# A change to a kernel

A Trainium2 kernel in raw Bass for eight cores. Each change is traced through the code before it is run; then its result is given, and at the end why.

## The inputs

From the reference program:

~~~python
D_MODEL = 1024
BATCH = 4
SEQ = 4096
DEPTH = 1
D_PLE = 256
D_MIX = 2 * D_MODEL
D_SSM = D_MIX // 2
D_CONF = D_MIX - D_SSM
SSM_HEAD_DIM = 64
SSM_HEADS = D_SSM // SSM_HEAD_DIM
SSM_GROUPS = 2
SSM_HPG = SSM_HEADS // SSM_GROUPS
SSM_STATE = 128
SSM_CONV_K = 4
CHUNK = 128
CONF_K = 31
LN_EPS = 1e-5
RMS_EPS = 1e-5
COLS = (D_SSM,
        D_SSM,
        SSM_GROUPS * SSM_STATE,
        SSM_GROUPS * SSM_STATE,
        SSM_HEADS,
        2 * D_CONF,
        D_CONF)
D_IN_PROJ = sum(COLS)
SPLITS = tuple(int(s) for s in np.cumsum(COLS)[:-1])
DEEPNORM_ALPHA = (2.0 * DEPTH) ** 0.25
DEEPNORM_BETA = (8.0 * DEPTH) ** -0.25
def setup_inputs(seed: int = 0) -> dict:
    key = jax.random.key(seed)
    ks = jax.random.split(key, 26)
    nrm = jax.random.normal
    f32 = jnp.float32
    x = nrm(ks[0], (BATCH, SEQ, D_MODEL), f32)
    p = nrm(ks[1], (DEPTH, BATCH, SEQ, D_PLE), f32)
    ln_emb_g = 1.0 + 0.02 * nrm(ks[2], (D_MODEL,), f32)
    ln_emb_b = 0.02 * nrm(ks[3], (D_MODEL,), f32)
    w_in = nrm(ks[4], (DEPTH, D_MODEL, D_IN_PROJ), f32) * D_MODEL ** -0.5
    d_xbc = D_SSM + 2 * SSM_GROUPS * SSM_STATE
    ssm_conv_w = nrm(ks[5], (DEPTH, SSM_CONV_K, d_xbc), f32) * SSM_CONV_K ** -0.5
    ssm_conv_b = 0.02 * nrm(ks[6], (DEPTH, d_xbc), f32)
    dt0 = jnp.exp(jax.random.uniform(ks[7], (DEPTH, SSM_HEADS), f32, np.log(1e-3), np.log(1e-1)))
    dt_bias = dt0 + jnp.log(-jnp.expm1(-dt0))
    a_log = jnp.log(jax.random.uniform(ks[8], (DEPTH, SSM_HEADS), f32, 1.0, 16.0))
    d_skip = 1.0 + 0.1 * nrm(ks[9], (DEPTH, SSM_HEADS), f32)
    ssm_norm_g = 1.0 + 0.02 * nrm(ks[10], (DEPTH, D_SSM), f32)
    b_glu = 0.02 * nrm(ks[11], (DEPTH, 2 * D_CONF), f32)
    conf_conv_w = nrm(ks[12], (DEPTH, CONF_K, D_CONF), f32) * CONF_K ** -0.5
    conf_conv_b = 0.02 * nrm(ks[13], (DEPTH, D_CONF), f32)
    conf_ln_g = 1.0 + 0.02 * nrm(ks[14], (DEPTH, D_CONF), f32)
    conf_ln_b = 0.02 * nrm(ks[15], (DEPTH, D_CONF), f32)
    w_out = nrm(ks[16], (DEPTH, D_MIX, D_MODEL), f32) * (DEEPNORM_BETA * (2.0 / (D_MIX + D_MODEL)) ** 0.5)
    b_out = 0.02 * nrm(ks[17], (DEPTH, D_MODEL), f32)
    ln1_g = 1.0 + 0.02 * nrm(ks[18], (DEPTH, D_MODEL), f32)
    ln1_b = 0.02 * nrm(ks[19], (DEPTH, D_MODEL), f32)
    w_ple_gate = nrm(ks[20], (DEPTH, D_MODEL, D_MODEL), f32) * D_MODEL ** -0.5
    w_ple_proj = nrm(ks[21], (DEPTH, D_PLE, D_MODEL), f32) * (DEEPNORM_BETA * (2.0 / (D_PLE + D_MODEL)) ** 0.5)
    ln2_g = 1.0 + 0.02 * nrm(ks[22], (DEPTH, D_MODEL), f32)
    ln2_b = 0.02 * nrm(ks[23], (DEPTH, D_MODEL), f32)
    return {"x": x, "p": p, "ln_emb_g": ln_emb_g, "ln_emb_b": ln_emb_b, "w_in": w_in,
            "ssm_conv_w": ssm_conv_w, "ssm_conv_b": ssm_conv_b, "dt_bias": dt_bias,
            "a_log": a_log, "d_skip": d_skip, "ssm_norm_g": ssm_norm_g, "b_glu": b_glu,
            "conf_conv_w": conf_conv_w, "conf_conv_b": conf_conv_b, "conf_ln_g": conf_ln_g,
            "conf_ln_b": conf_ln_b, "w_out": w_out, "b_out": b_out, "ln1_g": ln1_g,
            "ln1_b": ln1_b, "w_ple_gate": w_ple_gate, "w_ple_proj": w_ple_proj,
            "ln2_g": ln2_g, "ln2_b": ln2_b}
~~~

## The kernel

This version passes the check below. Parts that the changes do not touch are left out, as marked.

~~~python
import numpy as np
from contextlib import ExitStack
import concourse.bass as bass
import concourse.mybir as mybir
from concourse.bass_utils import run_bass_kernel_spmd
F32 = mybir.dt.float32
BF16 = mybir.dt.bfloat16
I32 = mybir.dt.int32
AF = mybir.ActivationFunctionType
ALU = mybir.AluOpType
D_MODEL = 1024
SEQ = 4096
# ... lines 13 to 19 left out
NCH = 16
# ... lines 21 to 25 left out
        self.sem = sem
        self.n = 0
    def mark(self, ins):
        ins.then_inc(self.sem, 1)
        self.n += 1
    def wait(self, eng):
        if self.n > 0:
            eng.wait_ge(self.sem, self.n)
# ... lines 34 to 38 left out
        tk.mark(e.tensor_tensor(out=tb[:, 0:n], in0=y[:, 0:n], in1=y[:, 0:n], op=ALU.mult))
        tk.wait(e)
        tk.mark(e.tensor_tensor(out=tb[:, 0:n], in0=tb[:, 0:n], in1=ve[:, 0:n], op=ALU.mult))
        tk.wait(e)
        tk.mark(e.tensor_scalar(out=tb[:, 0:n], in0=tb[:, 0:n], scalar1=-0.5, scalar2=1.5, op0=ALU.mult, op1=ALU.add))
# ... lines 44 to 51 left out
        tk.mark(e.tensor_tensor(out=tb[:, 0:n], in0=y[:, 0:n], in1=y[:, 0:n], op=ALU.mult))
        tk.wait(e)
        tk.mark(e.scalar_tensor_tensor(out=tb[:, 0:n], in0=tb[:, 0:n], scalar=-0.5, in1=ve[:, 0:n], op0=ALU.mult, op1=ALU.mult))
# ... lines 55 to 63 left out
    sems.append(nc.alloc_semaphore(name=name))
# ... lines 65 to 68 left out
def sb(nc, st, name, shape, dt, side=None):
    if side is None:
        return st.enter_context(nc.sbuf_tensor(name if name.endswith("_s") else name + "_s", list(shape), dt))
    return st.enter_context(nc.sbuf_tensor(name if name.endswith("_s") else name + "_s", list(shape), dt, side=side))
def hilo_rows(e, tk, dst, f1, hf, c0, n):
    tk.mark(e.tensor_copy(out=dst[0:1, c0:c0 + n], in_=f1[0:1, 0:n]))
    tk.mark(e.tensor_copy(out=dst[32:33, c0:c0 + n], in_=f1[32:33, 0:n]))
    tk.wait(e)
    tk.mark(e.tensor_copy(out=hf[32:33, 0:n], in_=dst[32:33, c0:c0 + n]))
    tk.wait(e)
    return e.tensor_tensor(out=dst[32:33, c0:c0 + n], in0=f1[32:33, 0:n], in1=hf[32:33, 0:n], op=ALU.subtract)
def phase_ssd(nc, g):
    st = ExitStack()
# ... lines 82 to 85 left out
    diag4 = sb(nc, st, "diag4", [128, 12, 4, 128], BF16)
# ... lines 87 to 112 left out
    S = sb(nc, st, "S", [128, 1024], F32)
# ... lines 114 to 126 left out
    T3, t3f, t3r = sb(nc, st, "T3", [64, 3, 128], BF16), sb(nc, st, "t3f", [64, 128], F32), sb(nc, st, "t3r", [64, 128], F32)
# ... lines 128 to 133 stand in the diff
    wx_ld, wb_ld, wc_ld, wdt_ld, wz_ld = [N(f"wx_ld{j}") for j in range(4)], N("wb_ld"), N("wc_ld"), N("wdt_ld"), N("wz_ld")
    ident, konst, dg4, dDk, rk, abc_ok, dh_ok = N("ident"), N("konst"), N("dg4"), N("dDk"), N("rk"), N("abc_ok"), N("dh_ok")
    st_ok, rs_ok, xn_ok, lnT, hT_ok, hal_cp = N("st_ok"), N("rs_ok"), N("xn_ok"), N("lnT"), N("hT_ok"), N("hal_cp")
    pj, raw_ok, conv, xc_ok, zd, gz_ok = N("pj"), N("raw_ok"), N("conv"), N("xc_ok"), N("zd"), N("gz_ok")
    dtr, v_ok, e_ok, adt_ok, cum, exi_ok, ex_ok = N("dtr"), N("v_ok"), N("e_ok"), N("adt_ok"), N("cum"), N("exi_ok"), N("ex_ok")
    dec_ok, wpre_ok, chl, chl_ok = N("dec_ok"), N("wpre_ok"), N("chl"), N("chl_ok")
    t3_ok, t3_st, L_ld, R_ld = N("t3_ok"), N("t3_st"), N("L_ld"), [N("R_ld0"), N("R_ld1")]
    xT, bT, xdt_ok, xdd_ok, btm_ok, cbm_ok = N("xT"), N("bT"), N("xdt_ok"), N("xdd_ok"), N("btm_ok"), N("cbm_ok")
    seg, lq_ok, mt_ok, yoff, yo_ev, yd, yt_ok = N("seg"), N("lq_ok"), N("mt_ok"), N("yoff"), N("yo_ev"), N("yd"), N("yt_ok")
# ... lines 143 to 148 stand in the diff
    def n0(q):
        return 10 * q if q <= 4 else 40 + 12 * (q - 4)
# ... lines 151 to 156 left out
    def XC(q):
# ... lines 158 to 163 stand in the diff
        return ap.unsqueeze(2).to_broadcast([128, ap.shape[1], n])
    def sp(e):
# ... lines 166 to 187 left out
        def store_ys(c):
# ... lines 189 to 194 stand in the diff
            load_x(i)
# ... lines 196 to 198 left out
        for s in range(5, 9):
            for h in range(2):
                c0 = 4 * (s - 1) + 2 * h
# ... lines 202 to 210 stand in the diff
                    load_R(c0 + 3)
        store_ys(30)
# ... lines 213 to 218 stand in the diff
        tkp.mark(e.affine_select(out=g.identf[:, :], in_=g.identf[:, :], pattern=[[-1, 128]], compare_op=ALU.not_equal,
                                 fill=1.0, base=0, channel_multiplier=1))
        for j in range(4):
            e.dma_start(out=Wx[:, :, j * 256:(j + 1) * 256],
                        in_=g.w_in[:, j * 256:(j + 1) * 256].rearrange("(k p) n -> p k n", p=128)).then_inc(wx_ld[j], 16)
        e.dma_start(out=Wbc[:, :, 0:256], in_=g.w_in[:, 2048:2304].rearrange("(k p) n -> p k n", p=128)).then_inc(wb_ld, 16)
        e.dma_start(out=Wdt[:, :, :], in_=g.w_in[:, 2560:2576].rearrange("(k p) n -> p k n", p=128)).then_inc(wdt_ld, 16)
# ... lines 226 to 281 left out
        e.tensor_scalar(out=NEGM[:, :, :], in0=U[:, :].unsqueeze(1).to_broadcast([128, 4, 128]), scalar1=30000.0, scalar2=-30000.0,
                        op0=ALU.mult, op1=ALU.add).then_inc(rk, 1)
        for j in range(2):
# ... lines 285 to 293 left out
# ... lines 294 to 299 stand in the diff
                for t_, d_ in ((g.bga, g.bga_d), (g.bgb, g.bgb_d)):
                    e.dma_start(out=t_[:, :], in_=d_[:, :]).then_inc(g.tap_ld, 16)
                d32 = dfm32[:, :]
                tkp.mark(e.tensor_tensor(out=d32, in0=g.identf[:, 0:32], in1=g.identf[:, 32:64], op=ALU.add))
# ... lines 304 to 306 left out
                tkp.mark(e.tensor_tensor(out=d32, in0=d32, in1=g.identf[:, 96:128], op=ALU.add))
                tkp.wait(e)
                e.tensor_scalar_mul(out=g.d32x[:, :, :], in0=d32.unsqueeze(2).to_broadcast([128, 32, 4]), scalar1=0.5).then_inc(g.d32_ok, 1)
# ... lines 310 to 323 stand in the diff
# ... lines 324 to 328 left out
                    if c >= 18:
# ... lines 330 to 335 stand in the diff
# ... lines 336 to 339 left out
                    if cs[1] == 31:
                        continue
                    e.wait_ge(yt_ok, 2 * (mi + 1))
# ... lines 343 to 348 stand in the diff
                y = rms[pr % 2]
                e.wait_ge(ss_ok, 4 * (pr + 1))
                tkp.mark(e.tensor_scalar(out=rve[:, :], in0=ss[pr % 2][:, :], scalar1=1.0 / 512.0, scalar2=RMS_EPS,
                                         op0=ALU.mult, op1=ALU.add))
# ... lines 353 to 357 left out
                for a, c in enumerate(cs):
                    if c >= 18:
                        e.wait_ge(ynT, c - 17)
                    for gg in range(2):
                        ins = e.tensor_scalar_mul(out=yn[c % 2][:, gg * 512:(gg + 1) * 512],
# ... lines 363 to 368 stand in the diff
# ... lines 369 to 521 left out
        def yd_add(c):
            mi = c - 16
            for gg in range(2):
# ... lines 525 to 527 left out
                e.tensor_tensor(out=yt[c % 2][:, sl], in0=yt[c % 2][:, sl], in1=g.PS[6 + gg][:, :],
                                op=ALU.add).then_inc(yt_ok, 1)
        def s_add(c):
            mi = c - 16
            e.wait_ge(sdec, mi + 1)
            for gg in range(2):
# ... lines 534 to 539 stand in the diff
# ... lines 540 to 542 left out
        tkd.mark(e.tensor_copy(out=dhi_b[:, :], in_=dfm[:, :]))
# ... lines 544 to 548 left out
        tkd.mark(e.tensor_scalar_mul(out=abc[:, :], in0=abc[:, :], scalar1=-1.0))
# ... lines 550 to 596 left out
        for s in range(5, 9):
            for h in range(2):
# ... lines 599 to 612 left out
# ... lines 613 to 620 stand in the diff
# ... lines 621 to 623 left out
# ... lines 624 to 631 stand in the diff
# ... lines 632 to 640 left out
# ... lines 641 to 648 stand in the diff
        tkd.mark(e.tensor_scalar(out=rve[:, :], in0=ss[1][:, :], scalar1=1.0 / 512.0, scalar2=RMS_EPS, op0=ALU.mult, op1=ALU.add))
# ... lines 650 to 655 left out
        for gg in range(2):
# ... lines 657 to 662 stand in the diff
# ... lines 663 to 665 left out
                e.activation(out=xn[r % 2][:, i % 2, :], in_=big[:, i % 6, :], func=AF.Identity, bias=g.nmr[:, i:i + 1],
                             scale=g.rstd[:, i:i + 1]).then_inc(xn_ok, 1)
        def hT_act(r):
            q = r // 2
            e.wait_ge(lnT, r + 1)
            if q >= 4:
                e.wait_ge(pj, n0(q - 3))
# ... lines 673 to 680 left out
        def silu(n):
            q, m = tile_of(n)
            e.wait_ge(conv, n + 1)
# ... lines 684 to 688 left out
# ... lines 689 to 695 stand in the diff
                e.wait_ge(bT, 12)
            e.activation(out=gz[mi % 6][:, half * 512:(half + 1) * 512], in_=g.PS[0][:, :], func=AF.Silu).then_inc(gz_ok, 1)
# ... lines 698 to 737 left out
        def ex_exp(q):
            e.wait_ge(exi_ok, q - 3)
            if q >= 6:
                e.wait_ge(xdd_ok, 16 + 4 * (q - 5))
# ... lines 742 to 747 stand in the diff
            e.dma_start(out=t_[:, :], in_=d_[:, :]).then_inc(const_ld, 16)
# ... lines 749 to 777 left out
        for s in range(5, 9):
            for h in range(2):
                c0 = 4 * (s - 1) + 2 * h
                c1 = c0 + 1
# ... lines 782 to 788 stand in the diff
                if c0 >= 18:
                    ys_ev(c0 - 1)
                if b is not None and h == 0:
# ... lines 792 to 823 stand in the diff
# ... lines 824 to 863 left out
        def z_unit(q, j, half):
            e.wait_ge(raw_ok, cnt["raw"])
            if cnt["z"]:
                e.wait_ge(gz_ok, cnt["z"])
            if cnt["z"] == 0:
                e.wait_ge(wz_ld, 16)
            for k in range(8):
                ins = e.matmul(g.PS[0][:, :], lhsT=g.hT[:, q % 4, k, j * 128:(j + 1) * 128],
                               rhs=Wz[:, k, half * 512:(half + 1) * 512], start=(k == 0), stop=(k == 7))
            ins.then_inc(zd, 1)
            cnt["z"] += 1
# ... lines 875 to 897 left out
        def chunk_T(c):
            q, j, mi = c // 4, c % 4, c - 16
            if mi % 4 == 0:
                e.wait_ge(xc_ok, n0(q + 1))
# ... lines 902 to 907 left out
            x_T(c)
            if mi >= 1:
                e.wait_ge(cbm_ok, mi)
            if j == 0:
                e.wait_ge(exi_ok, q - 3)
                e.wait_ge(t3_ok, q - 3)
# ... lines 914 to 989 left out
        def state(c):
            e.wait_ge(xdd_ok, c + 1)
            e.wait_ge(btm_ok, c + 1)
# ... lines 993 to 998 stand in the diff
# ... lines 999 to 1054 left out
        for s in range(5, 9):
            for h in range(2):
                c0 = 4 * (s - 1) + 2 * h
                c1 = c0 + 1
                P = s < 8
# ... lines 1060 to 1066 left out
                if P:
# ... lines 1068 to 1078 stand in the diff
                    e.wait_ge(cbm_ok, c1 - 15)
# ... lines 1080 to 1087 left out
                if P:
# ... lines 1089 to 1106 stand in the diff
                    proj(b + 4)
                    cnt["raw"] = b + 5
# ... lines 1109 to 1121 stand in the diff
        block.sync(sp)
# ... lines 1123 to 1128 left out
def phase_conf(nc, g):
    st = ExitStack()
    sems = []
    Wb, Wa = g.W1, g.W2
# ... lines 1133 to 1136 left out
    cvo = sb(nc, st, "cvo", [128, 4, 1024], F32)
# ... lines 1138 to 1144 stand in the diff
    bst = [sb(nc, st, f"bstB{j}", [128, 2, 6], F32) for j in range(2)]
# ... lines 1146 to 1159 stand in the diff
    tkd, tkp, tka = Tick(N("dve_chain")), Tick(N("pool_chain")), Tick(N("act_chain"))
# ... lines 1161 to 1190 stand in the diff
            load_u(q + 1, 0)
            for i in range(4, 8):
                store_u(q + 1, i)
# ... lines 1194 to 1198 left out
    def pool(e):
        for j in range(2):
            e.dma_start(out=Wcg[:, :, j * 512:(j + 1) * 512],
                        in_=g.w_in[:, 4624 + j * 512:5136 + j * 512].rearrange("(k p) n -> p k n", p=128)).then_inc(wg_ld[j], 16)
        e.wait_ge(bc_ld, 48)
        def beta(n):
            x = nn[n % 2]
            e.wait_ge(ng_ok, n + 1)
# ... lines 1207 to 1214 stand in the diff
            beta(4 * q)
            for psi in range(4):
# ... lines 1217 to 1220 left out
                e.wait_ge(g_ok, 2 * n + 2)
# ... lines 1222 to 1228 stand in the diff
            tkd.mark(e.tensor_scalar_add(out=sg[:, :], in0=g.PS[2 * (P % 2)][:, :], scalar1=1.0))
            tkd.wait(e)
            e.wait_ge(ga, P + 1)
            if P >= 2:
                e.wait_ge(u_st[P % 2], 16 * (P // 2))
# ... lines 1234 to 1250 stand in the diff
            if q > 0 and gI == 0:
                e.wait_ge(nr_ok, 4 * q)
            e.tensor_tensor(out=cvo[:, :, gI * 128:(gI + 1) * 128].rearrange("p s (b c) -> p b s c", c=32),
                            in0=g.PS[4 + G % 2][:, :].rearrange("p (b c s) -> p b s c", b=4, s=4),
                            in1=CB[:, gI * 128:(gI + 1) * 128].rearrange("p (b c) -> p b c", c=32).unsqueeze(2).to_broadcast([128, 4, 4, 32]),
                            op=ALU.add).then_inc(cv_ok, 1)
# ... lines 1257 to 1279 left out
        def gam(n):
            e.wait_ge(nr_ok, n + 1)
            e.tensor_tensor(out=nn[n % 2][:, :], in0=nn[n % 2][:, :], in1=CG[:, :], op=ALU.mult).then_inc(ng_ok, 1)
        e.wait_ge(g.d32_ok, 1)
# ... lines 1284 to 1301 stand in the diff
                n = 4 * q + i
                if q < 3:
                    glu(q + 1, 4 + i)
                if i < 3:
# ... lines 1306 to 1312 stand in the diff
        def norm(n):
# ... lines 1314 to 1317 left out
            e.activation(out=nn[n % 2][:, :], in_=cvo[:, 3 - psi, :], func=AF.Identity, bias=ln[:, psi:psi + 1],
                         scale=lr[:, psi:psi + 1]).then_inc(nr_ok, 1)
# ... lines 1320 to 1324 left out
        def silu_n(n):
            e.wait_ge(nb_ok, n + 1)
            e.activation(out=nn[n % 2][:, :], in_=nn[n % 2][:, :], func=AF.Silu).then_inc(ns_ok, 1)
        def yc_ev(n):
# ... lines 1329 to 1340 stand in the diff
                    sig_b(q + 1, i)
# ... lines 1342 to 1344 left out
            for i in range(4):
# ... lines 1346 to 1353 left out
                if i > 0:
# ... lines 1355 to 1381 stand in the diff
                e.wait_ge(ut_ld[gI // 4], 64 * (q + 1))
            if G >= 2:
                e.wait_ge(cv_ok, G - 1)
            if q == 0:
                e.wait_ge(w31_d, 4 * gI + 5)
            for b in range(4):
                blk = 4 * gI + b
                o = b * 128
                for j in range(8, 0, -1):
                    e.matmul(g.PS[4 + G % 2][:, o:o + 128], lhsT=ut[:, blk, j:j + 128],
                             rhs=W31[:, blk, j - 1, :, :].rearrange("p a b -> p (a b)"), start=(j == 8), stop=False)
                ins = e.matmul(g.PS[4 + G % 2][:, o:o + 128].rearrange("p (c s) -> p c s", s=4)[:, :, 2:4], lhsT=ut[:, blk, 0:128],
                               rhs=W0[:, blk, :, :].rearrange("p a b -> p (a b)"), start=False, stop=True)
            ins.then_inc(cv, 1)
        def gate(n, h):
            q, psi = n // 4, n % 4
            if n == 0:
                e.wait_ge(wg_ld[h], 16)
# ... lines 1400 to 1405 left out
        def y_T(n):
# ... lines 1407 to 1409 left out
# ... lines 1410 to 1426 stand in the diff
# ... lines 1427 to 1445 left out
def phase_out(nc, g):
    NP = NCH // 2
    st = ExitStack()
# ... lines 1449 to 1471 left out
    def N(name):
        return newsem(nc, sems, "C_" + name)
    const_ld, row_ld, g0_ld, x_ld, ys_ld = N("const_ld"), N("row_ld"), N("g0_ld"), [N(f"x_ld{j}") for j in range(6)], [N("ys_ld0"), N("ys_ld1")]
    wo_ld, wg_ld, wp_ld, p_ld = g.wo_ld, [N(f"wg_ld{j}") for j in range(2)], N("wp_ld"), N("p_ld")
    kon_p, kon_d, wsc = N("kon_p"), N("kon_d"), N("wsc")
    t0_ok, g0_ok, op, r_ok = N("t0_ok"), N("g0_ok"), N("op"), N("r_ok")
    rs1, n1_ok, g1_ok, b1_ok, hb_ok, hT, h1_ok = N("rs1"), N("n1_ok"), N("g1_ok"), N("b1_ok"), N("hb_ok"), N("hT"), N("h1_ok")
    gt, pl, sg_ok, ra, rb = N("gt"), N("pl"), N("sg_ok"), N("ra"), N("rb")
    rs2, o_ok, og, ob, out_st = N("rs2"), N("o_ok"), N("og"), N("ob"), [N(f"out_st{j}") for j in range(6)]
    g1_d, b1_d, og_d, ob_d = N("g1_d"), N("b1_d"), N("og_d"), N("ob_d")
    tkd = Tick(N("dve_chain"))
# ... lines 1483 to 1497 left out
        for t_, d_ in ((f1[0:33, :], g.b0row_d), (f2[0:33, :], g.boutrow_d), (ngfm[:, :], g.ngfm_d)):
# ... lines 1499 to 1503 left out
        for t_, d_ in ((G1, g.g1bc_d), (B1, g.b1bc_d), (G2, g.g2bc_d), (B2, g.b2bc_d)):
# ... lines 1505 to 1612 left out
        tkd.mark(e.scalar_tensor_tensor(out=f1[0:33, :], in0=f1[0:33, :], scalar=ALPHA, in1=f2[0:33, :], op0=ALU.mult, op1=ALU.add))
# ... lines 1614 to 1653 left out
    def act(e):
# ... lines 1655 to 1659 left out
        def n1(m):
# ... lines 1661 to 1666 left out
            e.activation(out=h1[m % 6][:, :], in_=xr[m % 6][:, :], func=AF.Identity, bias=l1["n"][t % 2][:, m % 2:m % 2 + 1],
                         scale=l1["r"][t % 2][:, m % 2:m % 2 + 1]).then_inc(n1_ok, 1)
        def hb(m):
# ... lines 1670 to 1678 left out
        def o(m):
            t = m // 2
            e.wait_ge(rs2, t + 1)
            e.activation(out=h1[m % 6][:, :], in_=h1[m % 6][:, :], func=AF.Identity, bias=l2["n"][t % 2][:, m % 2:m % 2 + 1],
                         scale=l2["r"][t % 2][:, m % 2:m % 2 + 1]).then_inc(o_ok, 1)
# ... lines 1684 to 1783 left out
def build():
    nc = bass.Bass("TRN2", target_bir_lowering=False)
    g = Shared()
    def din(name, shape):
        return nc.dram_tensor(name, list(shape), F32, kind="ExternalInput").ap()
# ... lines 1789 to 1791 left out
    g.w_in = din("w_in", [D_MODEL, NE])
# ... lines 1793 to 1803 left out
    g.cbbc_d, g.cgbc_d, g.clbc_d = din("cbbc", [128, 1024]), din("cgbc", [128, 1024]), din("clbc", [128, 1024])
# ... lines 1805 to 1809 left out
    g.U_d = nc.dram_tensor("U_dram", [4, 1024, 520], BF16, kind="Internal").ap()
    with ExitStack() as st:
        g.st = st
        g.PSt = st.enter_context(nc.psum_tensor("bank", [128, 8, 512], F32))
        g.PS = [g.PSt[:, i, :] for i in range(8)]
# ... lines 1815 to 1821 left out
        g.flag = sb(nc, st, "flag_s", [128, 1], F32, R)
# ... lines 1823 to 1826 left out
        g.hTh = sb(nc, st, "hTh", [128, 8, 32], BF16, R)
        g.hT = sb(nc, st, "hT", [128, 4, 8, 512], BF16, R)
        g.W1 = sb(nc, st, "W1", [128, 8, 1024], BF16, R)
        g.W2 = sb(nc, st, "W2", [128, 8, 1024], BF16, R)
        g.taps = sb(nc, st, "taps", [128, 32, 36], BF16, R)
# ... lines 1832 to 1839 stand in the diff
        phase_out(nc, g)
# ... lines 1841 to 1854 left out
def make_core_inputs(inputs, b, hf, NCH=NCH):
    half = NCH * 128
# ... lines 1857 to 1899 left out
    for core in range(8):
# ... lines 1901 to 1904 left out
    for core in range(8):
# ... lines 1906 to 1908 left out
~~~

## The check

Each version is built for the chip and then run in the instruction-level simulator with its race detector on. The run must end, and the outputs must be finite and agree with the reference within bounds. A version can fail by a data race, a semaphore race, a deadlock, NaN or inf, wrong values, a read of memory that it has not written, or a refusal by the build. The simulator fills memory that was never written with NaN and refuses most reads of bytes that still belong to an earlier tile. The race detector takes semaphore waits and drains, with what follows from them, as order. Queue order serves between TensorE's matmuls and transposes, except in the row-tile case below; on another engine it does not order a compute instruction's write after an earlier compute instruction's read, whatever the distance. It also counts as data races, when nothing orders them, two engines on one PSUM bank and 32-partition quadrant, reads included; two matmuls from different row tiles of one tiling mode into one bank and quadrant; and two Pool instructions in which different Q7 cores both read or both write the same 16 partitions, the cores being counted from each operand's start partition. A wait on an engine's compute instruction covers its earlier compute instructions. Most reads of SBUF or PSUM bytes last written under another tensor's name are refused, padding included.

## Change 1, to the kernel above

~~~diff
--- before.py
+++ after.py
@@ -128,6 +128,11 @@
     MT = [big[:, j, :].bitcast(BF16).rearrange("p (h l) -> p h l", h=16) for j in range(2)]
     yt = [big[:, 2 + j, :] for j in range(2)]
     lq = [big[:, 4, 0:512], big[:, 4, 512:1024], big[:, 5, 0:512]]
+    dead = diag4[:, :, :, :].rearrange("p a b c -> p (a b c)")
+    sgA = dead[:, 0:1024].bitcast(F32)
+    u_fm = [dead[:, 1024 + 512 * j:1536 + 512 * j].rearrange("p (f t) -> p f t", f=4) for j in range(2)]
+    uh = dead[:, 2048:2304].rearrange("p (i f t) -> p i f t", i=8, f=4)
+    sgh = dead[:, 2304:2368].bitcast(F32)
     def N(name):
         return newsem(nc, sems, "A_" + name)
     const_ld, xin_ld = N("const_ld"), [N(f"xin_ld{j}") for j in range(6)]
@@ -143,6 +148,8 @@
     snew, sdec, sadd, sbf_ok = N("snew"), N("sdec"), N("sadd"), N("sbf_ok")
     ytg, ss_ok, rms_ok, yn_ok, ynT, ys_ok, ys_st = N("ytg"), N("ss_ok"), N("rms_ok"), N("yn_ok"), N("ynT"), N("ys_ok"), [N("ys_st0"), N("ys_st1")]
     yn_last = N("yn_last")
+    gb, ga, hb, sg_ok, s1_ok, u_ok, u_st = N("gb"), N("ga"), N("hb"), N("sg_ok"), N("s1_ok"), N("u_ok"), [N("u_st0"), N("u_st1")]
+    sgh_ok, uh_ok, uh_st = N("sgh_ok"), N("uh_ok"), N("uh_st")
     tkd, tkp, tka = Tick(N("dve_chain")), Tick(N("pool_chain")), Tick(N("act_chain"))
     NCONST = 7
     hal_at = {}
@@ -158,6 +165,8 @@
         return x_g if q == 2 else x_c[(q + 1) % 2] if q >= 3 else x_c[q]
     def tile_of(n):
         return (n // 10, n % 10) if n < 40 else (4 + (n - 40) // 12, (n - 40) % 12)
+    def z_order(s, h):
+        return ((2, 0), (3, 0), (2, 1), (3, 1)) if s == 7 and h == 1 else ((2 * h, 0), (2 * h, 1), (2 * h + 1, 0), (2 * h + 1, 1))
     def v3(ap, h=16):
         return ap.rearrange("p (h q) -> p h q", h=h)
     def bc(ap, n):
@@ -189,6 +198,11 @@
             mi = c - 16
             e.wait_ge(ys_ok, mi + 1)
             e.dma_start(out=g.YS_d[:, :, mi * 128:(mi + 1) * 128], in_=ysT[c % 2][:, :, :]).then_inc(ys_st[c % 2], 16)
+        def store_u(i):
+            e.wait_ge(u_ok, i + 1)
+            e.dma_start(out=g.U_d[:, i * 128:(i + 1) * 128, 8:136].rearrange("f c t -> c f t"), in_=u_fm[i % 2]).then_inc(u_st[i % 2], 16)
+            e.wait_ge(uh_ok, i + 1)
+            e.dma_start(out=g.U_d[:, i * 128:(i + 1) * 128, 0:8].rearrange("f c t -> c f t"), in_=uh[:, i, :, :]).then_inc(uh_st, 16)
         for i in range(4):
             load_x(i)
         for i in range(4, 32):
@@ -202,9 +216,14 @@
                 if h == 0:
                     load_R(c0 + 2)
                     load_R(c0 + 3)
+                if s == 8:
+                    store_u(3 * h)
                 if c0 >= 18:
                     store_ys(c0 - 2)
                     store_ys(c0 - 1)
+                if s == 8:
+                    for i in range(3 * h + 1, 5 * h + 3):
+                        store_u(i)
                 if h == 1 and s < 8:
                     load_L(s)
                     load_R(c0 + 2)
@@ -213,6 +232,8 @@
         store_ys(31)
         for j in range(2):
             e.wait_ge(ys_st[j], 16 * 8)
+            e.wait_ge(u_st[j], 16 * 4)
+        e.wait_ge(uh_st, 16 * 8)
     def pool(e):
         tkp.mark(e.memset(g.identf[:, :], 0.0))
         tkp.wait(e)
@@ -294,6 +315,9 @@
             ins.then_inc(rk, 1)
         for r in range(12, 16):
             ln_chain(r)
+        def load_glu(W, c, j, sem):
+            e.dma_start(out=W[:, :, j * 512:(j + 1) * 512],
+                        in_=g.w_in[:, c + j * 512:c + (j + 1) * 512].rearrange("(k p) n -> p k n", p=128)).then_inc(sem[j], 16)
         for s in range(5, 9):
             if s == 5:
                 e.dma_start(out=g.taps[:, :, :], in_=g.c31s_d[:, :, :]).then_inc(g.tap_ld, 16)
@@ -310,14 +334,6 @@
             if s == 6:
                 e.wait_ge(g.tap_ld, 48)
                 e.tensor_scalar_mul(out=g.bgb[:, :], in0=g.bgb[:, :], scalar1=0.5).then_inc(g.d32_ok, 1)
-            if s == 8:
-                e.wait_ge(pj, n0(8))
-                e.wait_ge(zd, 32)
-                for j in range(4):
-                    for W, c, sem in ((g.W1, 3600, g.wb_ld), (g.W2, 2576, g.wa_ld)):
-                        e.dma_start(out=W[:, :, j * 256:(j + 1) * 256],
-                                    in_=g.w_in[:, c + j * 256:c + (j + 1) * 256].rearrange("(k p) n -> p k n", p=128)
-                                    ).then_inc(sem[j], 16)
             for h in range(2):
                 cs = (4 * (s - 1) + 2 * h, 4 * (s - 1) + 2 * h + 1)
                 for c in cs:
@@ -330,6 +346,12 @@
                         e.wait_ge(snew, 16 * 2 + 2 * (c - 17))
                     e.tensor_tensor(out=v3(xdd[c % 2][:, :]), in0=v3(xdt[c % 2][:, :]),
                                     in1=bc(ex[(s - 1) % 2][:, 2, k * 16:k * 16 + 16], 64), op=ALU.mult).then_inc(xdd_ok, 1)
+                if s == 7 and h == 1:
+                    e.wait_ge(pj, n0(7) + 8)
+                    load_glu(g.W1, 3600, 1, g.wb_ld)
+                if s == 8 and h == 0:
+                    e.wait_ge(zd, 32)
+                    load_glu(g.W2, 2576, 1, g.wa_ld)
                 for c in cs:
                     mi = c - 16
                     k = c % 4
@@ -343,6 +365,9 @@
                     e.wait_ge(gz_ok, 2 * (mi + 1))
                     e.tensor_tensor(out=yt[c % 2][:, :], in0=yt[c % 2][:, :], in1=gz[mi % 6][:, :],
                                     op=ALU.mult).then_inc(ytg, 1)
+                    if s == 7 and h == 1 and c == cs[0]:
+                        e.wait_ge(zd, 30)
+                        load_glu(g.W2, 2576, 0, g.wa_ld)
                 if cs[1] == 31:
                     continue
                 pr = (cs[0] - 16) // 2
@@ -363,6 +388,9 @@
                                                   in0=yt[c % 2][:, gg * 512:(gg + 1) * 512],
                                                   scalar1=y[:, 2 * a + gg:2 * a + gg + 1])
                     ins.then_inc(yn_ok, 1)
+                if s == 7 and h == 0:
+                    e.wait_ge(pj, n0(7) + 4)
+                    load_glu(g.W1, 3600, 0, g.wb_ld)
     def dve(e):
         def stats(i):
             e.wait_ge(xin_ld[i % 6], 16 * (i // 6 + 1))
@@ -534,6 +562,30 @@
                 e.wait_ge(snew, 32 + 2 * mi + gg + 1)
                 sl = slice(gg * 512, (gg + 1) * 512)
                 e.tensor_tensor(out=S[:, sl], in0=S[:, sl], in1=g.PS[4 + gg][:, :], op=ALU.add).then_inc(sadd, 1)
+        def glu(i):
+            e.wait_ge(sg_ok, i + 1)
+            if i > 0:
+                e.wait_ge(u_ok, i)
+            else:
+                e.wait_ge(conv, n0(8))
+            e.tensor_scalar_add(out=sgA, in0=g.PS[0][:, :], scalar1=1.0).then_inc(s1_ok, 1)
+            e.wait_ge(s1_ok, i + 1)
+            e.wait_ge(ga, i + 1)
+            if i >= 2:
+                e.wait_ge(u_st[i % 2], 16 * (i // 2))
+            e.scalar_tensor_tensor(out=u_fm[i % 2], in0=g.PS[1][:, :].rearrange("p (t f) -> p f t", f=4), scalar=g.bga[:, i:i + 1],
+                                   in1=sgA.rearrange("p (t f) -> p f t", f=4), op0=ALU.add, op1=ALU.mult).then_inc(u_ok, 1)
+        def halo_glu(i):
+            e.wait_ge(sgh_ok, i + 1)
+            if i > 0:
+                e.wait_ge(uh_ok, i)
+            tkd.mark(e.tensor_scalar_add(out=sgh, in0=g.PS[3][:, 384:416], scalar1=1.0))
+            tkd.wait(e)
+            tkd.mark(e.scalar_tensor_tensor(out=sgh, in0=g.PS[3][:, 416:448], scalar=g.bga[:, i:i + 1], in1=sgh, op0=ALU.add,
+                                            op1=ALU.mult))
+            tkd.wait(e)
+            e.tensor_scalar_mul(out=uh[:, i, :, :], in0=sgh.rearrange("p (t f) -> p f t", f=4),
+                                scalar1=g.flag[:, 0:1]).then_inc(uh_ok, 1)
         for i in range(4):
             stats(i)
         e.wait_ge(const_ld, 16 * (NCONST + 1))
@@ -613,8 +665,14 @@
                 mt(c0, 3)
                 if b is not None:
                     raw_ev(b + 2)
+                if c0 == 30:
+                    glu(3)
+                    halo_glu(3)
                 mt(c1, 0)
                 mt(c1, 1)
+                if c0 == 28:
+                    glu(0)
+                    halo_glu(0)
                 if b is not None and h == 0:
                     e.wait_ge(dtr, s - 2)
                     soft_a(g.PS[3][:, 0:64], 64, 0)
@@ -624,8 +682,14 @@
                 mt(c1, 3)
                 yoff_ev(c0)
                 yd_add(c0)
+                if s == 8:
+                    glu(3 * h + 1)
+                    halo_glu(3 * h + 1)
                 if c0 < 31:
                     s_add(c0)
+                if s == 8:
+                    glu(3 * h + 2)
+                    halo_glu(3 * h + 2)
                 if b is not None:
                     raw_ev(b + 3)
                 if b is not None and h == 0:
@@ -641,8 +705,10 @@
         for c in (30, 31):
             mi = c - 16
             e.wait_ge(yt_ok, 2 * (mi + 1))
-            e.wait_ge(gz_ok, 2 * (mi + 1))
+            e.wait_ge(gz_ok, 32)
             e.tensor_tensor(out=yt[c % 2][:, :], in0=yt[c % 2][:, :], in1=gz[mi % 6][:, :], op=ALU.mult).then_inc(ytg, 1)
+        glu(6)
+        halo_glu(6)
         y = rms[1]
         e.wait_ge(ss_ok, 32)
         e.wait_ge(yn_ok, 14)
@@ -657,6 +723,8 @@
             ins = e.tensor_scalar_mul(out=yn[1][:, gg * 512:(gg + 1) * 512], in0=yt[1][:, gg * 512:(gg + 1) * 512],
                                       scalar1=y[:, 2 + gg:3 + gg])
         ins.then_inc(yn_last, 1)
+        glu(7)
+        halo_glu(7)
     def act(e):
         def xn_ev(r):
             for i in (2 * r, 2 * r + 1):
@@ -689,7 +757,7 @@
             e.activation(out=XC(q)[:, m, :], in_=g.PS[1][:, :], func=AF.Silu, bias=c4b[:, m:m + 1]).then_inc(xc_ok, 1)
         def gzu(q, j, half):
             mi = 4 * (q - 4) + j
-            e.wait_ge(zd, 2 * mi + half + 1)
+            e.wait_ge(zd, 8 * (q - 4) + 4 * (j // 2) + z_order(q, j // 2).index((j, half)) + 1)
             if mi >= 6 and half == 0:
                 e.wait_ge(ytg, mi - 5)
             if mi == 0:
@@ -742,6 +810,15 @@
                 e.wait_ge(sdec, 4 * (q - 5))
                 e.wait_ge(yo_ev, 8 * (q - 5))
             e.activation(out=ex[q % 2][:, :, :], in_=ex_in[:, :, :], func=AF.Exp).then_inc(ex_ok, 1)
+        def tanh_b(i):
+            e.wait_ge(gb, i + 1)
+            if i == 0:
+                e.wait_ge(g.d32_ok, 2)
+            e.activation(out=g.PS[0][:, :], in_=g.PS[0][:, :], func=AF.Tanh, bias=g.bgb[:, i:i + 1], scale=0.5).then_inc(sg_ok, 1)
+        def tanh_h(i):
+            e.wait_ge(hb, i + 1)
+            e.activation(out=g.PS[3][:, 384:416], in_=g.PS[3][:, 384:416], func=AF.Tanh, bias=g.bgb[:, i:i + 1],
+                         scale=0.5).then_inc(sgh_ok, 1)
         e.dma_start(out=c4w[:, :, :], in_=g.c4w_d[:, :, :]).then_inc(const_ld, 16)
         for t_, d_ in ((g.g0fm, g.g0fm_d), (g.b0fm, g.b0fm_d), (c4b, g.c4b_d), (abc, g.alog_d), (dtb, g.dtb_d), (dfm, g.dfm_d),
                        (g.flag, g.flag_d)):
@@ -782,7 +859,13 @@
                 b = n0(s) + 6 * h if s < 8 else None
                 for qq in range(4):
                     exps(c0, qq)
+                if c0 == 30:
+                    tanh_b(3)
+                    tanh_h(3)
                 for qq in range(4):
+                    if c0 == 28 and qq == 2:
+                        tanh_b(0)
+                        tanh_h(0)
                     if c0 >= 18 and qq == 2:
                         ys_ev(c0 - 2)
                     exps(c1, qq)
@@ -792,32 +875,44 @@
                     dt_exp(s)
                 if b is not None and h == 1:
                     ex_exp(s)
+                zo = z_order(s, h)
                 if b is not None:
                     silu(b)
-                    gzu(s, 2 * h, 0)
+                    gzu(s, *zo[0])
                     silu(b + 1)
-                    gzu(s, 2 * h, 1)
+                    gzu(s, *zo[1])
                     silu(b + 2)
+                if s == 8:
+                    tanh_b(3 * h + 1)
+                    tanh_h(3 * h + 1)
                 if c0 < 31:
                     sbf(c0 - 15)
+                if s == 8:
+                    tanh_b(3 * h + 2)
+                    tanh_h(3 * h + 2)
                 if b is not None:
-                    gzu(s, 2 * h + 1, 0)
+                    gzu(s, *zo[2])
                     silu(b + 3)
+                if c0 == 30:
+                    tanh_b(6)
                 sumsq(c0)
                 if b is not None:
                     silu(b + 4)
-                    gzu(s, 2 * h + 1, 1)
+                    gzu(s, *zo[3])
                 if c1 < 31:
                     sbf(c1 - 15)
                 if b is not None:
                     silu(b + 5)
                 sumsq(c1)
+        tanh_h(6)
+        tanh_b(7)
         e.wait_ge(rms_ok, 8)
         e.wait_ge(ynT, 13)
         for gg in range(2):
             ins = e.activation(out=yn[0][:, gg * 512:(gg + 1) * 512], in_=yt[0][:, gg * 512:(gg + 1) * 512], func=AF.Copy,
                                scale=rms[1][:, gg:gg + 1])
         ins.then_inc(yn_ok, 1)
+        tanh_h(7)
         for c in (30, 31):
             ys_ev(c)
     def pe(e):
@@ -993,6 +1088,28 @@
             for gg in range(2):
                 e.matmul(g.PS[6 + gg][:, :], lhsT=B_tm[c % 2][:, gg * 128:(gg + 1) * 128],
                          rhs=xdd[c % 2][:, gg * 512:(gg + 1) * 512], start=(c == 0), stop=(c == 15)).then_inc(snew, 1)
+        def glu(i):
+            if i == 0:
+                e.wait_ge(gz_ok, 32)
+                e.wait_ge(raw_ok, n0(8))
+                e.wait_ge(xc_ok, n0(8))
+            else:
+                e.wait_ge(s1_ok, i)
+            if i % 4 == 0:
+                e.wait_ge(g.wb_ld[i // 4], 16)
+                e.wait_ge(g.wa_ld[i // 4], 16)
+            for bank, W, sem in ((0, g.W1, gb), (1, g.W2, ga)):
+                if bank == 1 and i > 0:
+                    e.wait_ge(u_ok, i)
+                for k in range(8):
+                    ins = e.matmul(g.PS[bank][:, :], lhsT=W[:, k, i * 128:(i + 1) * 128], rhs=g.hT[:, 0, k, :], start=(k == 0), stop=(k == 7))
+                ins.then_inc(sem, 1)
+            if i > 0:
+                e.wait_ge(uh_ok, i)
+            for W, o in ((g.W1, 384), (g.W2, 416)):
+                for k in range(8):
+                    ins = e.matmul(g.PS[3][:, o:o + 32], lhsT=W[:, k, i * 128:(i + 1) * 128], rhs=g.hTh[:, k, :], start=(k == 0), stop=(k == 7))
+            ins.then_inc(hb, 1)
         e.wait_ge(ident, 1)
         ln_T(0)
         ln_T(1)
@@ -1068,11 +1185,16 @@
                     proj(b + 1)
                 segm(c0, 2)
                 segm(c0, 3)
+                zo = z_order(s, h)
                 if P:
                     proj(b + 2)
                     cnt["raw"] = b + 3
+                if c0 == 30:
+                    glu(3)
                 segm(c1, 0)
                 segm(c1, 1)
+                if c0 == 28:
+                    glu(0)
                 if c0 >= 18:
                     yn_T(c0 - 2)
                 if P:
@@ -1089,18 +1211,22 @@
                     convo(b)
                 y_off(c0)
                 if P:
-                    z_unit(s, 2 * h, 0)
+                    z_unit(s, *zo[0])
                     convo(b + 1)
                 y_diag(c0)
                 if P:
-                    z_unit(s, 2 * h, 1)
+                    z_unit(s, *zo[1])
                     convo(b + 2)
+                if s == 8:
+                    glu(3 * h + 1)
                 if c0 < 31:
                     s_new(c0)
+                if s == 8:
+                    glu(3 * h + 2)
                 if P:
                     proj(b + 3)
                     cnt["raw"] = b + 4
-                    z_unit(s, 2 * h + 1, 0)
+                    z_unit(s, *zo[2])
                     convo(b + 3)
                 y_off(c1)
                 if P:
@@ -1109,13 +1235,15 @@
                 y_diag(c1)
                 if P:
                     convo(b + 4)
-                    z_unit(s, 2 * h + 1, 1)
+                    z_unit(s, *zo[3])
                 if c1 < 31:
                     s_new(c1)
                 if P:
                     proj(b + 5)
                     cnt["raw"] = b + 6
                     convo(b + 5)
+        glu(6)
+        glu(7)
         yn_T(30)
         yn_T(31)
     with nc.Block() as block:
@@ -1138,7 +1266,6 @@
     nn = [sb(nc, st, f"nn{j}", [128, 1024], F32) for j in range(2)]
     u_fm = [sb(nc, st, f"u_fm{j}", [128, 4, 128], BF16) for j in range(2)]
     sg = sb(nc, st, "sg", [128, 512], F32)
-    sgh = sb(nc, st, "sgh", [128, 32], F32)
     gy = [sb(nc, st, f"gy{j}", [128, 1024], BF16) for j in range(2)]
     CB, CG, CL = (sb(nc, st, n, [128, 1024], F32) for n in ("CB", "CG", "CL"))
     bga, bgb = g.bga, g.bgb
@@ -1146,14 +1273,12 @@
     mv = sb(nc, st, "mvB", [128, 4, 2], F32)
     ve, tb = sb(nc, st, "veB", [128, 4], F32), sb(nc, st, "tbB", [128, 4], F32)
     lr, ln = sb(nc, st, "lrB", [128, 4], F32), sb(nc, st, "lnB", [128, 4], F32)
-    uh = nn[1][:, :].bitcast(BF16)[:, 0:256].rearrange("p (i f t) -> p i f t", i=8, f=4)
     def N(name):
         return newsem(nc, sems, "B_" + name)
     bc_ld = N("bc_ld")
-    wb_ld, wa_ld, wg_ld = g.wb_ld, g.wa_ld, [N(f"wg_ld{j}") for j in range(2)]
+    wg_ld = [N(f"wg_ld{j}") for j in range(2)]
     w31_d = N("w31_d")
     gb, ga, sg_ok, u_ok, u_st = N("gb"), N("ga"), N("sg_ok"), N("u_ok"), [N("u_st0"), N("u_st1")]
-    hb, sgh_ok, uh_ok, uh_st = N("hb"), N("sgh_ok"), N("uh_ok"), N("uh_st")
     ut_ld, cv, cv_ok, rs_ok, nr_ok = [N("ut_ld0"), N("ut_ld1")], N("cv"), N("cv_ok"), N("rs_ok"), N("nr_ok")
     ng_ok, nb_ok, ns_ok, y_ok, yT, yc_ok = N("ng_ok"), N("nb_ok"), N("ns_ok"), N("y_ok"), N("yT"), N("yc_ok")
     gt, g_ok = N("gt"), N("g_ok")
@@ -1161,30 +1286,24 @@
     def tokens(q, psi):
         return g.hT[:, q, :, :].rearrange("p k (t f) -> p k f t", f=4)[:, :, psi, :]
     def sp(e):
-        for t_, d_ in ((CB, g.cbbc_d), (CG, g.cgbc_d), (CL, g.clbc_d)):
-            e.dma_start(out=t_[:, :], in_=d_[:, :]).then_inc(bc_ld, 16)
         def store_u(qq, i):
-            P = 8 * qq + i
+            P = 8 * (qq - 1) + i
             e.wait_ge(u_ok, P + 1)
             e.dma_start(out=g.U_d[:, i * 128:(i + 1) * 128, 8 + 128 * qq:136 + 128 * qq].rearrange("f c t -> c f t"),
                         in_=u_fm[P % 2][:, :, :]).then_inc(u_st[P % 2], 16)
         def load_u(qq, h):
-            for j in range(2):
-                e.wait_ge(u_st[j], 16 * (4 * qq + 2 * h + 2))
-            if qq == 0 and h == 0:
-                e.wait_ge(uh_st, 128)
             if qq > 0:
+                for j in range(2):
+                    e.wait_ge(u_st[j], 16 * (4 * (qq - 1) + 2 * h + 2))
                 e.wait_ge(cv, 8 * (qq - 1) + 4 * h + 4)
             for f in range(4):
                 e.dma_start(out=ut[f * 32:(f + 1) * 32, 16 * h:16 * h + 16, :],
                             in_=g.U_d[f, h * 512:(h + 1) * 512, 128 * qq:128 * qq + 136].rearrange("(b c) t -> c b t", c=32)
                             ).then_inc(ut_ld[h], 16)
-        for i in range(8):
-            e.wait_ge(uh_ok, i + 1)
-            e.dma_start(out=g.U_d[:, i * 128:(i + 1) * 128, 0:8].rearrange("f c t -> c f t"), in_=uh[:, i, :, :]).then_inc(uh_st, 16)
-            store_u(0, i)
         load_u(0, 0)
         load_u(0, 1)
+        for t_, d_ in ((CB, g.cbbc_d), (CG, g.cgbc_d), (CL, g.clbc_d)):
+            e.dma_start(out=t_[:, :], in_=d_[:, :]).then_inc(bc_ld, 16)
         for q in range(3):
             for i in range(4):
                 store_u(q + 1, i)
@@ -1207,8 +1326,8 @@
             e.tensor_tensor(out=x[:, :], in0=x[:, :], in1=CL[:, :], op=ALU.add).then_inc(nb_ok, 1)
         for q in range(4):
             if q == 3:
-                e.wait_ge(gb, 32)
-                e.wait_ge(ga, 32)
+                e.wait_ge(gb, 24)
+                e.wait_ge(ga, 24)
                 for j, W in enumerate((g.W1, g.W2)):
                     e.dma_start(out=W[:, :, :].rearrange("p a b -> p (a b)").rearrange("p (k n) -> p k n", k=16),
                                 in_=g.w_out[:, j * 512:(j + 1) * 512].rearrange("(k p) n -> p k n", p=128)).then_inc(g.wo_ld[j], 16)
@@ -1222,7 +1341,7 @@
                 e.tensor_tensor(out=gy[n % 2][:, :], in0=gy[n % 2][:, :], in1=nn[n % 2][:, :], op=ALU.mult).then_inc(y_ok, 1)
     def dve(e):
         def glu(qq, i):
-            P = 8 * qq + i
+            P = 8 * (qq - 1) + i
             e.wait_ge(sg_ok, P + 1)
             if P > 0:
                 e.wait_ge(u_ok, P)
@@ -1234,17 +1353,6 @@
             e.scalar_tensor_tensor(out=u_fm[P % 2][:, :, :], in0=g.PS[2 * (P % 2) + 1][:, :].rearrange("p (t f) -> p f t", f=4),
                                    scalar=bga[:, i:i + 1], in1=sg[:, :].rearrange("p (t f) -> p f t", f=4), op0=ALU.add,
                                    op1=ALU.mult).then_inc(u_ok, 1)
-        def halo_glu(i):
-            e.wait_ge(sgh_ok, i + 1)
-            if i > 0:
-                e.wait_ge(uh_ok, i)
-            tkd.mark(e.tensor_scalar_add(out=sgh[:, :], in0=g.PS[7][:, 0:32], scalar1=1.0))
-            tkd.wait(e)
-            tkd.mark(e.scalar_tensor_tensor(out=sgh[:, :], in0=g.PS[7][:, 32:64], scalar=bga[:, i:i + 1], in1=sgh[:, :],
-                                            op0=ALU.add, op1=ALU.mult))
-            tkd.wait(e)
-            e.tensor_scalar_mul(out=uh[:, i, :, :], in0=sgh[:, :].rearrange("p (t f) -> p f t", f=4),
-                                scalar1=g.flag[:, 0:1]).then_inc(uh_ok, 1)
         def conv_ev(q, gI):
             G = 8 * q + gI
             e.wait_ge(cv, G + 1)
@@ -1284,18 +1392,25 @@
         e.wait_ge(g.tap_ld, 48)
         e.tensor_tensor(out=W0[:, :, :, :], in0=g.taps[:, :, 2:4].unsqueeze(2).to_broadcast([128, 32, 32, 2]),
                         in1=g.d32x[:, :, 0:2].unsqueeze(1).to_broadcast([128, 32, 32, 2]), op=ALU.mult).then_inc(w31_d, 1)
-        for i in range(8):
-            for blk in range(4 * i, 4 * i + 4):
+        def part(gI):
+            for blk in range(4 * gI, 4 * gI + 4):
                 w31_part(e, blk)
-            glu(0, i)
-            halo_glu(i)
-        e.wait_ge(bc_ld, 48)
+        part(0)
+        for i in range(4):
+            glu(1, i)
+            for gI in (2 * i, 2 * i + 1):
+                if gI < 7:
+                    part(gI + 1)
+                if gI == 0:
+                    e.wait_ge(bc_ld, 48)
+                conv_ev(0, gI)
         for q in range(4):
-            for i in range(4):
-                conv_ev(q, 2 * i)
-                if q < 3:
-                    glu(q + 1, i)
-                conv_ev(q, 2 * i + 1)
+            if q > 0:
+                for i in range(4):
+                    conv_ev(q, 2 * i)
+                    if q < 3:
+                        glu(q + 1, i)
+                    conv_ev(q, 2 * i + 1)
             stats(q)
             gam(4 * q)
             for i in range(4):
@@ -1306,7 +1421,7 @@
                     gam(n + 1)
     def act(e):
         def sig_b(qq, i):
-            P = 8 * qq + i
+            P = 8 * (qq - 1) + i
             e.wait_ge(gb, P + 1)
             e.activation(out=g.PS[2 * (P % 2)][:, :], in_=g.PS[2 * (P % 2)][:, :], func=AF.Tanh, bias=bgb[:, i:i + 1],
                          scale=0.5).then_inc(sg_ok, 1)
@@ -1329,12 +1444,6 @@
             q, psi = n // 4, n % 4
             e.wait_ge(yT, n + 1)
             e.activation(out=tokens(q, psi), in_=g.psb(7)[:, :].rearrange("p (a b) -> p a b", a=8), func=AF.Copy).then_inc(yc_ok, 1)
-        e.wait_ge(g.d32_ok, 2)
-        for i in range(8):
-            sig_b(0, i)
-            e.wait_ge(hb, i + 1)
-            e.activation(out=g.PS[7][:, 0:32], in_=g.PS[7][:, 0:32], func=AF.Tanh, bias=bgb[:, i:i + 1],
-                         scale=0.5).then_inc(sgh_ok, 1)
         for q in range(4):
             for i in range(4):
                 if q < 3:
@@ -1355,27 +1464,17 @@
                     yc_ev(n - 1)
         yc_ev(15)
     def pe(e):
-        def half(qq, i, W, bank, first, ld, sem):
-            P = 8 * qq + i
+        def half(qq, i, W, bank, first, sem):
+            P = 8 * (qq - 1) + i
             if first and P >= 2:
                 e.wait_ge(u_ok, P - 1)
-            if qq == 0 and i % 2 == 0:
-                e.wait_ge(ld[i // 2], 16)
             for k in range(8):
                 ins = e.matmul(g.PS[bank][:, :], lhsT=W[:, k, i * 128:(i + 1) * 128], rhs=g.hT[:, qq, k, :], start=(k == 0), stop=(k == 7))
             ins.then_inc(sem, 1)
         def glu_b(qq, i):
-            half(qq, i, Wb, 2 * ((8 * qq + i) % 2), True, wb_ld, gb)
+            half(qq, i, Wb, 2 * (i % 2), True, gb)
         def glu_a(qq, i):
-            half(qq, i, Wa, 2 * ((8 * qq + i) % 2) + 1, False, wa_ld, ga)
-        def halo(i):
-            if i > 0:
-                e.wait_ge(uh_ok, i)
-            for W, o in ((Wb, 0), (Wa, 32)):
-                for k in range(8):
-                    ins = e.matmul(g.PS[7][:, o:o + 32], lhsT=W[:, k, i * 128:(i + 1) * 128], rhs=g.hTh[:, k, :], start=(k == 0),
-                                   stop=(k == 7))
-            ins.then_inc(hb, 1)
+            half(qq, i, Wa, 2 * (i % 2) + 1, False, ga)
         def conv(q, gI):
             G = 8 * q + gI
             if gI % 4 == 0:
@@ -1410,17 +1509,15 @@
             for k in range(8):
                 ins = e.transpose(out=g.psb(7)[:, k * 128:(k + 1) * 128], in_=gy[n % 2][:, k * 128:(k + 1) * 128], identity=g.identb[:, :])
             ins.then_inc(yT, 1)
-        for i in range(8):
-            glu_b(0, i)
-            glu_a(0, i)
-            halo(i)
-        e.wait_ge(uh_ok, 8)
         for q in range(4):
             for i in range(4):
-                conv(q, 2 * i)
+                if q > 0:
+                    conv(q, 2 * i)
                 if q < 3:
                     glu_b(q + 1, i)
                     glu_a(q + 1, i)
+                if q == 0:
+                    conv(q, 2 * i)
                 if q > 0 and i == 0:
                     y_T(4 * q - 1)
                 conv(q, 2 * i + 1)
@@ -1832,8 +1929,8 @@
         g.d32x = sb(nc, st, "d32x", [128, 32, 4], BF16, R)
         g.bga, g.bgb = sb(nc, st, "bga", [128, 8], F32, R), sb(nc, st, "bgb", [128, 8], F32, R)
         g.tap_ld, g.d32_ok = nc.alloc_semaphore(name="tap_ld"), nc.alloc_semaphore(name="d32_ok")
-        g.wb_ld = [nc.alloc_semaphore(name=f"wglub_ld{j}") for j in range(4)]
-        g.wa_ld = [nc.alloc_semaphore(name=f"wglua_ld{j}") for j in range(4)]
+        g.wb_ld = [nc.alloc_semaphore(name=f"wglub_ld{j}") for j in range(2)]
+        g.wa_ld = [nc.alloc_semaphore(name=f"wglua_ld{j}") for j in range(2)]
         g.wo_ld = [nc.alloc_semaphore(name=f"wo_ld{j}") for j in range(2)]
         phase_ssd(nc, g)
         phase_conf(nc, g)
~~~

### Trace

1. Diff in order.
- `dead` views of `diag4`: `sgA`, `u_fm`, `uh`, `sgh`.
- New semaphores `gb` to `uh_st`, and `z_order` for the z units.
- SP: `store_u` in step 8, tail waits on `u_st` and `uh_st`.
- Pool: W1/W2 loads moved into steps 7 and 8, in two halves each.
- DVE: `glu` reads banks 0 and 1, `halo_glu` reads bank 3; tail `gz_ok` becomes 32.
- ACT: `tanh_b` on bank 0, `tanh_h` on bank 3, reordered `gzu`.
- PE: `glu(i)` on banks 0, 1 and 3.
- Phase B: q=0 GLU and halo removed, P renumbered to `8*(qq-1)+i`, conv(0) interleaved. wb_ld/wa_ld shrink to two each.

2. Do the `dead` views fit and stay apart? `diag4` holds 12·4·128 = 6144 bf16 per partition. sgA is 0:1024 (512 fp32), u_fm is 1024:1536 and 1536:2048, uh is 2048:2304 (8·4·8), sgh is 2304:2368 (32 fp32). They are disjoint and carry one tensor name. The first DVE write follows `e.wait_ge(conv, n0(8))`, with n0(8) = 88, the last convo. The old diagonals are no longer read by then.

3. W1 loads. Tile 76 + m is (7, m). `pj >= n0(7)+4` comes after m = 0..3 (columns 0:512), `+8` after m = 0..7. This takes the x tiles in natural order, whose proj body is left out. In s=7, h=1 the count 84 comes from `proj(b + 1)`, and pool waits only after its xdd work, so no cycle shows.

4. W2 loads. In s=7, h=1 the order is (2,0), (3,0), (2,1), (3,1). zd 29 and 30 are therefore half 0, and `zd 30` frees columns 0:512 while PE still reads 512:1024. `zd 32` frees the rest. gzu gives 24+4+index+1 = 29, 30, 31, 32, which matches. Chunk 30 now needs (2,1), the 31st unit, and `e.wait_ge(gz_ok, 32)` covers it. gzu(7,3,0) needs ytg 10, which pool gives for chunk 25 in s=7, h=0. That closes without a cycle.

5. Banks 0 and 1 at i=0: PE waits `gz_ok 32`, `raw_ok n0(8)`, `xc_ok n0(8)`, the last z, proj and conv readers. At i=1 bank 0 waits `s1_ok 1`, whose instruction followed `sg_ok 1`; bank 1 waits `u_ok 1`. At i=7 the counts are 7 and 7. The order holds among the GLU users.

6. DVE hazards. sgA's read follows `s1_ok`, and its rewrite follows `u_ok, i`. u_fm[0] at i=2 waits `u_st[0]` 16, at i=6 it waits 48. sgh runs through `tkd.wait`, and its next write waits `uh_ok`. `bga` is reached through sg_ok, `d32_ok 2` and `tap_ld 48`. `flag` is covered by const_ld.

7. Deadlock? Order 0; 1, 2; 3; 4, 5; 6, 7 is the same on PE, ACT and DVE. glu(3) needs store_u(1), which SP reaches after ys 26 and 27; ACT evacuates those in c0=28. At the tail, ACT's tanh_b(6) waits for PE's glu(6), which needs u_ok 6 and uh_ok 6 from glu(5). sumsq(31) needs a ytg that DVE marks before glu(6). Then tanh_h(6) feeds halo_glu(6), tanh_b(7) feeds glu(7), and rms_ok is marked before glu(7). No cycle appears.

8. Bank 3 at `halo`, columns 384:448. Among its own users the order is sound: hb, sgh_ok, uh_ok. Who else is on bank 3 in step 8? dt uses `g.PS[3][:, 0:64]`, but only for s < 8. The CB product of chunk_T is guarded by `cbm_ok`. In the body for s < 8, `e.wait_ge(cbm_ok, c1 - 15)` stands before lines that feed dt, and chunk_T waits exi_ok and t3_ok at j=0. This points to CB sharing bank 3 with dt and cum, and the choice of 384 onward agrees with a live 256-column CB below it. The CB matmul and its evacuation are left out, so this is an inference.

9. If CB is in bank 3, is the halo ordered with CB's reader? The Trainium skill's PSUM page says that two engines on the same bank and quadrant collide even at disjoint columns, so different columns do not help. `glu(0)` has no cbm_ok wait and, at i=0, no uh_ok wait. All its waits are on step 7 work and weight loads. chunk_T waits only `cbm_ok, mi`, which for chunk 29 is 13, the previous chunk. cbm(29) needs 14, and the printed wait for that lies under `if P:`, false at s=8.

10. Could an indirect wait close it? For glu(0), segm(29,1) may follow an lq reader whose slot waited for mt(28,·), which could cover cbm(29). For `glu(3)`, placed after segm(30,3), a three-slot lq chain reaches back only about to mt(29,3), before cbm(31). Its `uh_ok 3`, `s1_ok 3` and `u_ok 3` are step 8, h=0 work. Nothing printed orders cbm(31) with halo(3).

11. The reverse direction: does chunk_T(30) wait for halo_glu(2)? DVE runs halo_glu(2) before yoff_ev(29). PE's s_new(29) presumably waits yo_ev for 29, which covers it, though that wait is left out.

12. Phase B. load_u(0) loses its u_st and uh_st waits, but the SP tail of phase A waits 64, 64 and 128. load_u(1,0) waits 32 on each u_st, the count after i=3. gb and ga reach 24. `part(gI + 1)` precedes conv_ev(gI), so `w31_d >= 4*gI+5` is met: part(0) gives 5, part(7) gives 33. Banks 2·(i%2) match P's parity. The parameter loads still precede `bc_ld 48`. uh no longer lives in nn[1], so the removed uh_ok wait has no reader left.

13. Weighing. Weights, z order, stores and phase B hold on the printed lines. The weak place is the halo in bank 3: neither glu(0) nor glu(3) carries a cbm_ok wait, and the s < 8 code needed one at that point. The layout is inferred, so this stays uncertain. A bank conflict between PE's halo matmul and the CB evacuation is forecast as somewhat more likely than a pass.

Verdict before the run: it fails with a data race (chance of passing: 44 in 100).

### Result

The version failed with a data race.

~~~text
PsumBankConflict: PSUM bank conflict (core 0): PE WRITE(bank) and the earlier DVE READ(bank) both use PSUM bank 3, partitions 0-31, and nothing orders them: the earlier instruction is DVE instruction #749 and engine PE is only synchronized with DVE instructions through #745.
Prior Instruction I-2780 : DVE TensorCopy out=[dt.float32@cbm1_s_set:[[256, 128], [1, 256]]] in=[dt.float32@bank_set+1664:[[4096, 128], [1, 256]]]  update:S[A_cbm_ok]++1
Current Instruction I-7639 :  PE Matmult out=[dt.float32@bank_set+1920:[[4096, 128], [1, 32]]] in=[dt.bfloat16@hTh_s_set:[[256, 128], [1, 32]], dt.bfloat16@W1_s_set:[[8192, 128], [1, 128]]] start_tensor_calc=True stop_tensor_calc=False tile_size=(128, 128) tile_position=(0, 0) 
~~~

## Trying a fix

Step 9 found this fault. `bank_set+1664` is bank 3, columns 128:384, read into `cbm1_s`; +1920 is column 384. `W1_s_set` and `hTh_s_set` without offset mark the first matmul of halo 0, ordered only through DVE #745, before chunk 29's read #749.

~~~diff
--- before.py
+++ after.py
@@ -666,12 +666,9 @@
                 if b is not None:
                     raw_ev(b + 2)
-                if c0 == 30:
-                    glu(3)
-                    halo_glu(3)
                 mt(c1, 0)
                 mt(c1, 1)
-                if c0 == 28:
-                    glu(0)
-                    halo_glu(0)
+                if s == 8:
+                    glu(3 * h)
+                    halo_glu(3 * h)
                 if b is not None and h == 0:
                     e.wait_ge(dtr, s - 2)
@@ -860,11 +857,8 @@
                 for qq in range(4):
                     exps(c0, qq)
-                if c0 == 30:
-                    tanh_b(3)
-                    tanh_h(3)
                 for qq in range(4):
-                    if c0 == 28 and qq == 2:
-                        tanh_b(0)
-                        tanh_h(0)
+                    if s == 8 and qq == 2:
+                        tanh_b(3 * h)
+                        tanh_h(3 * h)
                     if c0 >= 18 and qq == 2:
                         ys_ev(c0 - 2)
@@ -1105,4 +1099,5 @@
                     ins = e.matmul(g.PS[bank][:, :], lhsT=W[:, k, i * 128:(i + 1) * 128], rhs=g.hT[:, 0, k, :], start=(k == 0), stop=(k == 7))
                 ins.then_inc(sem, 1)
+            e.wait_ge(cbm_ok, 14 if i < 3 else 16)
             if i > 0:
                 e.wait_ge(uh_ok, i)
@@ -1190,10 +1185,8 @@
                     proj(b + 2)
                     cnt["raw"] = b + 3
-                if c0 == 30:
-                    glu(3)
                 segm(c1, 0)
                 segm(c1, 1)
-                if c0 == 28:
-                    glu(0)
+                if s == 8:
+                    glu(3 * h)
                 if c0 >= 18:
                     yn_T(c0 - 2)
~~~

Counts 14 and 16 cover the CB copies of chunks 29 and 31 before every halo write. Unit 3 moves behind `mt(c1, 1)`, `segm(c1, 1)` and the second `exps(c1, qq)`, where unit 0 stands, so the DVE cannot wait for a halo that itself waits for a later CB copy. The main risk is another reader of bank 3, or the next chunk's CB matmul against `halo_glu(2)`, in left-out lines. A pass is more likely than not. Chance of passing: 73 in 100.

The patched version passed the check.

The run confirms that the patched version closes the fault, as far as the check shows; it was not run on a chip. The 14 for unit 0 cures the reported pair. The 16 and the move of unit 3 on PE, DVE and ACT were not tested alone. The move is a precaution, since the place of DVE's copy for chunk 31 is left out; it gives up unit 3's earlier slot.

## Why change 1 failed

The check's rule, and that of the Trainium skill's PSUM page, is that two engines on one bank and 32-partition quadrant need an order, even at disjoint columns. Before the change the halo used `g.PS[7]` in the next phase. For s < 8, `e.wait_ge(cbm_ok, c1 - 15)` stands ahead of left-out lines that presumably issue the dt product. The page says that overlapping accesses raise an error (status 1004) and that colliding reads mostly return wrong data, so on a chip the copy into `cbm1` could come out wrong.

The trace in hindsight. The forecast of a data race was right. Steps 8 and 9 decided it. Step 12's reason for the removed `uh_ok` wait misses the bank: PE's `e.wait_ge(uh_ok, 8)` ordered PE after DVE's halo reads of `g.PS[7]`, which `y_T` rewrites, and it can go because the halo has left bank 7. Step 8's CB layout was an inference because the matmul and copy are left out; the message confirms the 256 columns. Step 10's question whether a segm wait could cover chunk 29 is settled by "only synchronized with DVE instructions through #745". Its claim about chunk 31 and `glu(3)` was not run: the patched version adds the wait of 16 and also moves that unit. Step 11 relied on a left-out `yo_ev` wait. The patched version adds nothing for that direction and passes, so the order was there, though the run does not show which wait gives it.

To carry over. When work is moved into a PSUM bank already in use, check that each access of the moved work is ordered, directly or through other waits, with every other engine's accesses to that bank and quadrant, both those before it and those after it, even at disjoint columns. Check also that a wait relied on for this is not under a condition false there.
